# A change to a kernel

A Trainium2 kernel in raw Bass. Each change is traced through the code before it is run; then its result is given, and at the end why.

## The inputs

From the reference program:

~~~python
D_MODEL = 1024
BATCH = 1
SEQ = 1024
DEPTH = 1
BRANCH_WIDTH = D_MODEL // 2
HEAD_DIM = 64
N_BRANCH = 4
CONV_WIDTH_A = BRANCH_WIDTH
CONV_K = 3
NSA_HEADS = BRANCH_WIDTH // HEAD_DIM
NSA_KV_GROUPS = 2
NSA_REP = NSA_HEADS // NSA_KV_GROUPS
NSA_WIDTH = NSA_HEADS * HEAD_DIM
KV_WIDTH = NSA_KV_GROUPS * HEAD_DIM
CMP_BLOCK = 32
CMP_STRIDE = 16
SLC_BLOCK = 64
SLC_TOPN = 16
WIN = 512
Q_BLOCK = 128
NEG = -1e30
FORCE = 1e6
POOL_WINDOWS = (2, 4, 8, 16)
POOL_GROUPS = len(POOL_WINDOWS)
POOL_GROUP_DIM = BRANCH_WIDTH // POOL_GROUPS
POOL_WIDTH = BRANCH_WIDTH
SGU_CHUNK = 128
SGU_GROUPS = 4
SGU_WIDTH = BRANCH_WIDTH
SGU_GROUP_DIM = SGU_WIDTH // SGU_GROUPS
D_FF = 2816
FF_CONV_K = 3
RMS_EPS = 1e-6
IN_SPLITS = (CONV_WIDTH_A, CONV_WIDTH_A, CONV_WIDTH_A, NSA_WIDTH, 6 * KV_WIDTH, 3 * NSA_HEADS,
             POOL_WIDTH, 2 * SGU_WIDTH, N_BRANCH * D_MODEL)
N_IN = sum(IN_SPLITS)
kernel_name = 'hybrid_gated_parallel_mixer'
_drawn_inputs = setup_inputs
def setup_inputs(seed: int = 0) -> dict:
    key = jax.random.key(seed)
    k = jax.random.split(key, 20)
    f32 = jnp.float32
    nrm = lambda kk, shape: jax.random.normal(kk, shape, f32)
    L = DEPTH
    return {
        'x': nrm(k[0], (BATCH, SEQ, D_MODEL)),
        'norm1_g': 1.0 + 0.1 * nrm(k[1], (L, D_MODEL)),
        'w_in': nrm(k[2], (L, D_MODEL, N_IN)) * D_MODEL ** -0.5,
        'conv_a_w': nrm(k[3], (L, CONV_K, CONV_WIDTH_A)) * CONV_K ** -0.5,
        'qk_norm_g': 1.0 + 0.1 * nrm(k[4], (L, 4, HEAD_DIM)),
        'cmp_pe': 0.5 * nrm(k[5], (L, 2, CMP_BLOCK, HEAD_DIM)),
        'cmp_w1': nrm(k[6], (L, 2, CMP_BLOCK * HEAD_DIM, HEAD_DIM)) * (CMP_BLOCK * HEAD_DIM) ** -0.5,
        'cmp_w2': nrm(k[7], (L, 2, HEAD_DIM, HEAD_DIM)) * HEAD_DIM ** -0.5,
        'pool_w': nrm(k[8], (L, POOL_GROUPS, POOL_GROUP_DIM, POOL_GROUP_DIM)) * POOL_GROUP_DIM ** -0.5,
        'pool_scale': 1.0 + 0.1 * nrm(k[9], (L, POOL_WIDTH)),
        'sgu_norm_g': 1.0 + 0.1 * nrm(k[10], (L, SGU_WIDTH)),
        'sgu_w': nrm(k[11], (L, SGU_GROUPS, SGU_CHUNK, SGU_CHUNK)) * SGU_CHUNK ** -0.5,
        'sgu_b': 1.0 + 0.1 * nrm(k[12], (L, SGU_GROUPS, SGU_CHUNK)),
        'w_branch': nrm(k[13], (L, N_BRANCH, BRANCH_WIDTH, D_MODEL)) * BRANCH_WIDTH ** -0.5,
        'w_o': nrm(k[14], (L, D_MODEL, D_MODEL)) * D_MODEL ** -0.5,
        'norm2_g': 1.0 + 0.1 * nrm(k[15], (L, D_MODEL)),
        'w_up': nrm(k[16], (L, D_MODEL, 2 * D_FF)) * D_MODEL ** -0.5,
        'conv_ff_w': nrm(k[17], (L, FF_CONV_K, D_FF)) * FF_CONV_K ** -0.5,
        'w_down': nrm(k[18], (L, D_FF, D_MODEL)) * D_FF ** -0.5,
    }
def setup_inputs(seed=0):
    import zlib
    import numpy as np
    out = dict(_drawn_inputs(seed))
    spreads = {}
    factors = {'qk_norm_g': 8.0, 'sgu_norm_g': 2.76}
    for name, (base, spread) in spreads.items():
        noise = np.random.default_rng([zlib.crc32(name.encode()), seed]).standard_normal(out[name].shape)
        drawn = base * np.exp(spread * noise) if base else spread * noise
        out[name] = __import__('jax').numpy.asarray(drawn.astype(out[name].dtype))
    for name, factor in factors.items():
        out[name] = (out[name] * factor).astype(out[name].dtype)
    return out
~~~

## The kernel

This version passes the check below. Parts that the changes do not touch are left out, as marked.

~~~python
from contextlib import ExitStack
import numpy as np
import concourse.bass as bass
from concourse import mybir
ALU = mybir.AluOpType
ACT = mybir.ActivationFunctionType
F32 = mybir.dt.float32
F32R = mybir.dt.float32r
BF16 = mybir.dt.bfloat16
AX = mybir.AxisListType.X
P = 128
S = 1024
DM = 1024
BW = 512
HD = 64
GROUPS = 2
REP = 4
CMP_STRIDE = 16
CMP_BLOCK = 32
# ... lines 20 to 24 left out
TT = S // P
KT = DM // P
BK = BW // P
FT = D_FF // P
HALF = 512
NCMP = (S - CMP_BLOCK) // CMP_STRIDE + 1
CW = NCMP + 1
L16 = CMP_BLOCK // 2
# ... lines 33 to 39 left out
QW = REP * HD
GW = 3 * REP
PW = QW + 6 * HD + GW
SPLITS = 7
SPLIT_ORDER = (6, 0, 2, 3, 1, 4, 5)
# ... lines 45 to 47 left out
POOL_SPLITS = (4, 5)
SPLIT_DMAS = {c: 2 if 2 <= c < 6 else 1 for c in SPLIT_ORDER}
C_CA = 0
C_CF = C_CA + 3 * BK
C_PS = C_CF + 3 * FT
CHAN = C_PS + BK
DMA_SCRATCH = 2048
SBUF_BASE = 16512
SBUF_LOW = (DMA_SCRATCH - 16384) / 1024
KB = 1024
# ... lines 58 to 60 left out
class Chain:
    def __init__(self, eng, sem):
        self.eng, self.sem, self.n, self.base, self.at = eng, sem, 0, 0, 0
    def enter(self, i, per_turn):
        self.base, self.at, self.per_turn = i * per_turn, self.n, per_turn
# ... lines 66 to 73 left out
    def link(self, ins):
        self.mark(ins)
        self.wait()
STAGES = (("merge1", 16, 16), ("conv", 12, 12), ("merge0", 16, 16), ("v", 4, 0), ("pool", 4, 4), ("merge2", 16, 16),
          ("u", 4, 4), ("merge3", 16, 16), ("wo", 8, 0), ("ff", 0, 0))
PIECE = {name: sum(n for _, n, _ in STAGES[:i]) for i, (name, _, _) in enumerate(STAGES)}
CHUNK = {name: sum(n for _, _, n in STAGES[:i]) for i, (name, _, _) in enumerate(STAGES)}
# ... lines 81 to 99 stand in the diff
            tasks.append((i, "cmp", 0, CW, 1, g))
    return tasks
# ... lines 102 to 113 left out
def attention_slots(tasks):
# ... lines 115 to 117 left out
    last_unit = [first_unit[n] + tasks[n][4] - 1 for n in range(len(tasks))]
    slots, at = [], EARLY
    early = [(p,) + pieces[p] for p in range(EARLY)]
    for u in range(len(units) + LAG + 4):
        slot = dict(n=u, pieces=[], unit=None, values=None, turn=None, sum=None, final=None, evacuate=None)
# ... lines 123 to 143 left out
def build(nc, x, norm1_g, w_in, conv_a_w, qk_norm_g, cmp_pe, cmp_w1, cmp_w2, pool_w, pool_scale,
          sgu_norm_g, sgu_w, sgu_b, w_branch, w_o, norm2_g, w_up, conv_ff_w, w_down, out):
    tasks = attention_tasks()
    early, slots, last_unit, UNITS, PIECES = attention_slots(tasks)
# ... lines 148 to 155 left out
    with ExitStack() as ctx:
        def place(name, at_kb, shape, dt):
            return nc.alloc_sbuf_tensor_at(name, shape, dt, offset=SBUF_BASE + int(at_kb * KB))
        def sem(name):
            return ctx.enter_context(nc.semaphore(name))
# ... lines 161 to 167 left out
        w1 = place("w1", 72, [P, 2, L16, HD], F32)
# ... lines 169 to 171 left out
        wp_h = place("wp_h", 104, [P, KT, PW], F32R)
        wp_l = place("wp_l", 104 + KT * PW * 4 / KB, [P, KT, PW], F32R)
# ... lines 174 to 185 left out
        xn = place("xn", SBUF_LOW, [P, 2, DM], F32)
        norm1_b = place("norm1_b", SBUF_LOW + 8, [P, DM], F32)
        proj = place("proj", 186.125, [P, 2, PW], F32)
# ... lines 189 to 195 stand in the diff
        ring_h = place("ring_h", 104, [P, 2, 1024], F32R)
        ring_l = place("ring_l", 112, [P, 2, 1024], F32R)
# ... lines 198 to 252 left out
        def small(name, shape, dt=F32):
            n = int(np.prod(shape[1:])) * (2 if dt == BF16 else 4)
            t = place(name, cur[0], shape, dt)
            cur[0] += -(-n // 32) * 32 / KB
            assert cur[0] <= 207.8, cur[0]
            return t
        ident = small("ident", [P, P])
        identb = small("identb", [P, P], BF16)
        tri = small("tri", [P, P], BF16)
        wstart = small("wstart", [P, P], BF16)
        cmask = small("cmask", [P, TT, CW], BF16)
# ... lines 264 to 270 stand in the diff
        qa = small("qa", [P, 6])
        qr = small("qr", [P, 6])
        qy = small("qy", [P, 6])
        qt = small("qt", [P, 6])
# ... lines 275 to 290 stand in the diff
        const_loaded = sem("const_loaded")
        const2_loaded = sem("const2_loaded")
        w1_loaded = sem("w1_loaded")
        chan_turned = sem("chan_turned")
        chan_done = sem("chan_done")
# ... lines 296 to 300 left out
        xT_done = sem("xT_done")
# ... lines 302 to 309 left out
        wp_loaded = [sem(f"wp_loaded{c}") for c in range(SPLITS)]
        wph_pool = sem("wph_pool")
        wpl_pool = sem("wpl_pool")
        wph_done = sem("wph_done")
        wpl_done = sem("wpl_done")
        proj_done = sem("proj_done")
# ... lines 316 to 318 left out
        qn_done = sem("qn_done")
        qkh_done = sem("qkh_done")
        qkl_done = sem("qkl_done")
# ... lines 322 to 329 stand in the diff
        glog_done = sem("glog_done")
        gate_done = sem("gate_done")
# ... lines 332 to 335 left out
        s_done = sem("s_done")
# ... lines 337 to 414 left out
        dve_chain = sem("dve_chain")
        w_in_k = w_in[0].rearrange("(k p) n -> p k n", p=P)
        def wp_piece(t, c):
            if c < 2:
                return t[:, 4 * c:4 * c + 4, 0:QW]
            if c < 6:
                return t[:, 2 * (c - 2):2 * (c - 2) + 2, QW:QW + 6 * HD]
            return t[:, :, QW + 6 * HD:PW]
        def raw_piece(g, c):
            if c < 2:
                return raw[:, c, 0:4 * QW].rearrange("p (k n) -> p k n", k=4)
            if c < 6:
                return kv_raw[g][:, c - 2, :].rearrange("p (k n) -> p k n", k=2)
            return graw[:, :, :]
# ... lines 429 to 439 left out
        def turned_heads(T):
            return (2, 6, 7, P) if T == LAST else (4, 5, 6, 0)
# ... lines 442 to 448 stand in the diff
            b = first_bank + 2 * (t % 2)
# ... lines 450 to 465 left out
        def _(sp):
            def load_x(t):
                sp.dma_start(x_in[:, t, :], x[0, t * P:(t + 1) * P, :]).then_inc(x_loaded[t], 16)
            def projection_weights(g, c):
                if c < 2:
                    sp.dma_start(raw_piece(g, c), w_in_k[:, 4 * c:4 * c + 4,
                            COL_Q + g * QW:COL_Q + (g + 1) * QW]).then_inc(wp_loaded[c], 16)
                elif c < 6:
                    for k in range(2):
                        sp.dma_start(kv_columns(g, c, k), kv_source(g, c, k)).then_inc(wp_loaded[c], 16)
                else:
                    sp.dma_start(graw[:, :, :], w_in_k[:, :,
                            COL_GATE + g * GW:COL_GATE + (g + 1) * GW]).then_inc(wp_loaded[c], 16)
# ... lines 479 to 486 left out
            load_x(2)
# ... lines 488 to 496 stand in the diff
            sp.wait_ge(sq_done, JUNK)
            load_x(TT - 1)
            sp.wait_ge(xn_done, 4)
            for j in range(2):
                for half in range(2):
                    rows = cmp_w1[0, j, half * L16 * HD:(half + 1) * L16 * HD, :]
                    sp.dma_start(w1[half * HD:(half + 1) * HD, j, :, :],
                                  rows.rearrange("(l d) e -> d l e", d=HD)).then_inc(w1_loaded, 16)
            sp.wait_ge(wpl_done, SPLITS - len(POOL_SPLITS))
# ... lines 506 to 512 stand in the diff
                sp.dma_start(dst, src).then_inc(piece_loaded[slot], 16)
            def ring_piece(slot, k=KT):
                return raw[:, slot, 0:k * P].rearrange("p (k n) -> p k n", k=k)
            def load_merge(b, turn, m0):
# ... lines 517 to 519 left out
                for a in range(2):
                    load(turn * 4 + (m0 + 2 * a), 0, ring_piece(0), w_in_k[:, :, bass.ds(g0[a], P)])
# ... lines 522 to 528 stand in the diff
                col = (BW, 2 * BW, 0)[c % 3] + (c // 3) * P
# ... lines 530 to 590 left out
        def _(pool):
            nc.gpsimd.memset(ident[:, :], 0.0).then_inc(consts_made, 1)
# ... lines 593 to 604 left out
            nc.gpsimd.affine_select(out=cmask[:, :, :], in_=cmask[:, :, :], compare_op=ALU.is_ge, fill=NEG,
                                    base=1 - CMP_BLOCK, pattern=[[P, TT], [-CMP_STRIDE, CW]],
                                    channel_multiplier=1).then_inc(consts_made, 1)
            nc.gpsimd.affine_select(out=any31[:, :], in_=any31[:, :], compare_op=ALU.is_ge, fill=0.0,
# ... lines 609 to 624 stand in the diff
                    pool.wait_ge(both_done, both_at[n] + 1)
                if n >= MAXIMA:
                    pool.wait_ge(s_done, last_unit[n - MAXIMA] + 1)
# ... lines 628 to 630 left out
            pool.wait_ge(proj_done, NTILES)
            make_shift(0)
            for slot in slots:
                for at, n, *_ in slot["pieces"]:
                    if at + 1 == piece_end[n]:
                        make_shift(n)
                if slot["sum"] is not None:
                    i = slot["sum"]
                    pool.wait_ge(gated, 3 * i + 3)
                    o = [o_gated[:, (3 * i + b) % 4, :] for b in range(3)]
                    nc.gpsimd.tensor_tensor(o[0], o[0], o[1], ALU.add).then_inc(pool_chain, 1)
                    pool.wait_ge(pool_chain, i + 1)
                    nc.gpsimd.tensor_tensor(o[0], o[0], o[2], ALU.add).then_inc(summed, 1)
            pool.wait_ge(ol_done, NTILES)
# ... lines 645 to 670 left out
            with pool.Fori(0, SEVENS) as t:
# ... lines 672 to 676 left out
                nc.gpsimd.tensor_tensor(s1, raw_block[2], raw_block[3], ALU.add).then_inc(side_done, 1)
# ... lines 678 to 684 left out
        def _(act):
# ... lines 686 to 699 left out
            def high_x(t, half):
                act.wait_ge(xT_done if half else xT_first, t + 1)
                nc.scalar.activation(actT_h[:, 4 * half:4 * half + 4, t * P:(t + 1) * P], x_half(t, half),
                                     ACT.Copy).then_inc(xh_done if half else xh_first, 1)
            def high_weights(g, c):
                act.wait_ge(wp_loaded[c], (g + 1) * 16 * SPLIT_DMAS[c])
                if g:
                    act.wait_ge(*((wp_half, 1) if c in (0, 2, 3) else (proj_done, TT)))
                nc.scalar.activation(wp_piece(wp_h, c), raw_piece(g, c), ACT.Copy).then_inc(wph_done, 1)
# ... lines 709 to 723 left out
            def evacuate_transposes(T):
                g, t = divmod(T, TT)
                act.wait_ge(qkT_done, T + 1)
# ... lines 727 to 733 left out
                nc.scalar.activation(kcT[0:HD, :, t * P:(t + 1) * P], kc[0:HD, :, :], ACT.Copy)
# ... lines 735 to 746 stand in the diff
                nc.scalar.activation(xa[0:NCMP, 0, 1:2], xa[0:NCMP, 0, 0:1], ACT.Sqrt).then_inc(compress_act, 1)
            def compressed_keys(g, step):
                act.wait_ge(compress_pe, step)
                nc.scalar.activation(kcAB[g][:, :, 0:NCMP], bank[:, compress_bank(g), 384:384 + 2 * CW].rearrange(
                    "p (a n) -> p a n", a=2)[:, :, 0:NCMP], ACT.Copy).then_inc(compress_act, 1)
# ... lines 752 to 757 stand in the diff
            def heads_root(T):
                act.wait_ge(qa_done, T + 1)
                nc.scalar.activation(qr[:, :], qa[:, :], ACT.Sqrt).then_inc(qr_done, 1)
            def high_heads(T):
                g, t = divmod(T, TT)
                after(act, qkT_done, 0, T - 1)
                act.wait_ge(qn_done, T + 1)
                d = dup[:, T % 2, :, :]
                nc.scalar.activation(d[:, 0:REP, 0:HD].bitcast(F32R), qkn[:, 0:REP, :], ACT.Copy)
                kd = d[:, 4:8, :].rearrange("p (t a) (u d) -> p t a u d", a=2, u=2)
                for ty in range(2):
# ... lines 769 to 820 stand in the diff
                    nr = CW if tasks[n][1] == "cmp" else P
                    act.wait_ge(s_done, u + 1)
# ... lines 823 to 826 left out
                    nc.scalar.activation(pT_h[0:nr, u % RING, :], pT[0:nr, u % RING, :], ACT.Copy).then_inc(pth_done, 1)
                if slot["evacuate"] is not None:
                    n = slot["evacuate"]
                    act.wait_ge(pv_done, last_unit[n] + 1)
                    after(act, turned, 0, n - 1)
                    nc.scalar.activation(oT[:, n % 2, :], bank[0:HD + 1, 5 + n % 2, :], ACT.Copy).then_inc(evac_done, 1)
# ... lines 833 to 839 stand in the diff
            def high(m, slot, dst, src):
                act.wait_ge(piece_loaded[slot], (m // 2) * 16 + 16 if isinstance(m, int) else m)
                nc.scalar.activation(dst, src, ACT.Copy).then_inc(ph_done, 1)
            def high_ring(turn, per, m, c, slot, k=KT):
                act.wait_ge(piece_loaded[slot], turn * (per // 2 * 16) + (m // 2 * 16 + 16))
                act.wait_ge(mm_done, turn * per + (c + 1))
                nc.scalar.activation(ring_h[:, slot, 0:k * P], raw[:, slot, 0:k * P], ACT.Copy).then_inc(ph_done, 1)
            def merge(b, turn, m0, c0, t0, last=False, beside=None, beside_at=0):
                sig = sig_0 if b == 0 else sig_all
                for a in range(2):
                    for p in (2 * a, 2 * a + 1):
# ... lines 851 to 853 left out
                        if p == 2 * a:
# ... lines 855 to 858 left out
                            nc.scalar.activation(sig[:, a, :], flat[:, p * 1024:(p + 1) * 1024],
                                    ACT.Sigmoid).then_inc(sig_done, 1)
# ... lines 861 to 863 left out
            for c in range(3 * BK):
# ... lines 865 to 867 left out
                if c % 3 == 0:
# ... lines 869 to 871 left out
                    nc.scalar.activation(conv_c[:, q % 2, :], flat[:, (ck_ % 4) * 1024:(ck_ % 4 + 1) * 1024],
                            ACT.Copy).then_inc(convc_done, 1)
                if c % 3 == 2:
                    act.wait_ge(freed, 4 + ck_ + 1)
                    nc.scalar.activation(outb_h[:, q, :], conv_o[:, q % 2, :], ACT.Copy).then_inc(obh_done, 1)
# ... lines 877 to 1081 left out
        def _(dve):
            ch = Chain(dve, dve_chain)
# ... lines 1084 to 1099 left out
            def value_ones(g, zero):
                for a, one in ((v_h[g], 1.0), (v_l[g], 0.0)):
                    ch.link(nc.vector.tensor_scalar(a[:, :, :, HD:HD + 1],
                                                    zero[:, 0:2 * TT].rearrange("p (a t) -> p a t", a=2).unsqueeze(3),
                                                    0.0, one, ALU.mult, ALU.add))
# ... lines 1105 to 1123 left out
            def low_weights(g, c):
                order = SECOND_ORDER if g else SPLIT_ORDER
                dve.wait_ge(wph_done, g * (SPLITS - len(POOL_SPLITS)) + order.index(c) + 1)
                nc.vector.tensor_tensor(wp_piece(wp_l, c), raw_piece(g, c), wp_piece(wp_h, c).bitcast(F32),
                                        ALU.subtract).then_inc(wpl_done, 1)
# ... lines 1129 to 1159 left out
            def heads_inverse(T):
                inverse_root(qa[:, :], qr[:, :], qy[:, :], qt[:, :], 6, qr_done, T + 1)
            def evacuate_keys(T):
                g, t = divmod(T, TT)
                dve.wait_ge(qkT_done, T + 1)
                nc.vector.tensor_copy(kAB[g][:, :, t * P:(t + 1) * P],
                                      bank[:, turned_heads(T)[1], :].rearrange("p (a n) -> p a n", a=4)).then_inc(evk_done, 1)
            def heads_normed(T):
                pr = proj[:, T % 2, :]
                q = pr[:, 0:QW].rearrange("p (r d) -> p r d", d=HD)
                k = pr[:, QW:QW + 6 * HD].rearrange("p (t d) -> p t d", d=HD)[:, 2:6:2, :]
                nc.vector.tensor_tensor(qkn[:, 0:4, :], q, qy[:, 0:4].unsqueeze(2).broadcast_to([P, 4, HD]),
                        ALU.mult)
                ch.link(nc.vector.tensor_tensor(qkn[:, 4:6, :], k,
                        qy[:, 4:6].unsqueeze(2).broadcast_to([P, 2, HD]), ALU.mult))
                nc.vector.tensor_tensor(qkn[:, 0:4, :], qkn[:, 0:4, :],
                        gains[:, 0:1, :].broadcast_to([P, 4, HD]), ALU.mult)
                nc.vector.tensor_tensor(qkn[:, 4:6, :], qkn[:, 4:6, :], gains[:, 2:4, :],
                        ALU.mult).then_inc(qn_done, 1)
            def low_heads(T):
# ... lines 1180 to 1189 left out
                nc.vector.tensor_tensor(v_l[g][:, :, t, 0:HD], kv[:, 3:6:2, :], v_h[g][:, :, t, 0:HD].bitcast(F32),
                                        ALU.subtract).then_inc(qkl_done, 1)
            def row_maximum(at, n, r0, heads, c, w):
# ... lines 1193 to 1196 left out
                                        AX, ALU.max, negate=True).then_inc(max_done, 1)
                if at + 1 == piece_end[n] and n in wide:
# ... lines 1199 to 1204 stand in the diff
                    dve.wait_ge(const2_loaded, 16)
                    ch.link(nc.vector.tensor_scalar(gains[:, 0, :], gains[:, 0, :], HD ** -0.5, None, ALU.mult))
# ... lines 1207 to 1211 left out
                if T + 2 < TT:
                    low_x(T + 2, 0)
# ... lines 1214 to 1241 stand in the diff
                dve.wait_ge(compress_pe, step)
                b = compress_bank(g)
# ... lines 1244 to 1249 left out
                nc.vector.tensor_scalar(xa[0:NCMP, 0, 0:1], xa[0:NCMP, 0, 3:4], 1.0 / HD, EPS, ALU.mult,
                        ALU.add).then_inc(compress_dve, 1)
            def compressed_norm(g, rooted, step=0):
                inverse_root(xa[0:NCMP, 0, 0:1], xa[0:NCMP, 0, 1:2], xa[0:NCMP, 0, 2:3], xa[0:NCMP, 0, 3:4], 1, compress_act, rooted)
                ch.link(nc.vector.tensor_scalar(ck[0:NCMP, :], ck[0:NCMP, :], xa[0:NCMP, 0, 2:3], None, ALU.mult))
                ch.link(nc.vector.tensor_tensor(ck[0:NCMP, :], ck[0:NCMP, :], gains[0:NCMP, 1, :], ALU.mult))
                if step:
                    dve.wait_ge(compress_pe, step)
                twice = ck[0:NCMP, :].unsqueeze(1).broadcast_to([NCMP, 2, HD])
                ch.link(nc.vector.tensor_copy(ckd[0:NCMP, 0, :, :].bitcast(F32R), twice))
                nc.vector.tensor_tensor(ckd[0:NCMP, 1, :, :], twice, ckd[0:NCMP, 0, :, :],
                        ALU.subtract).then_inc(compress_dve, 1)
            dve.wait_ge(proj_done, NTILES)
            nc.vector.tensor_scalar(ones[:, :], ident[:, :], 0.0, 1.0, ALU.mult, ALU.add)
            compressed_pads(0)
# ... lines 1265 to 1273 stand in the diff
                nc.vector.tensor_tensor(pT_l[0:nr, u % RING, :], pT[0:nr, u % RING, :],
                                        pT_h[0:nr, u % RING, :].bitcast(F32), ALU.subtract).then_inc(ptl_done, 1)
            last = None
            for slot in slots:
                for piece in slot["pieces"]:
                    row_maximum(*piece)
# ... lines 1280 to 1294 stand in the diff
                    if n == 0:
                        dve.wait_ge(gate_done, 1)
# ... lines 1297 to 1306 left out
                    nc.vector.tensor_tensor(o_gated[:, n % 4, :].rearrange("p (r d) -> p r d", r=REP), o[:, :, 0:HD],
                                            wgt[:, :].unsqueeze(2).broadcast_to([P, REP,
                                                    HD]), ALU.mult).then_inc(gated, 1)
# ... lines 1310 to 1316 stand in the diff
            def low(turn, per, m, dst, src, hi):
                dve.wait_ge(ph_done, turn * per + (m + 1))
                nc.vector.tensor_tensor(dst, src, hi.bitcast(F32), ALU.subtract).then_inc(pl_done, 1)
# ... lines 1320 to 1322 left out
            def merge(b, turn, m0, c0, t0, last=False, beside=None, beside_at=0):
                sig = sig_0 if b == 0 else sig_all
                for a in range(2):
# ... lines 1326 to 1339 left out
                    else:
                        nc.vector.tensor_tensor(dst, dst, sig[:, a, :], ALU.add).then_inc(acc_done, 1)
# ... lines 1342 to 1595 left out
            def seven(u, last=False):
# ... lines 1597 to 1630 left out
                nc.vector.tensor_tensor(ffd[:, :], ffd[:, :], bank[:, 1, :], ALU.add).then_inc(other_done, 1)
# ... lines 1632 to 1653 left out
        def _(pe):
            pe.wait_ge(consts_made, 12)
            def turn_x(t, half):
# ... lines 1657 to 1665 left out
                ins.then_inc(xT_done if half else xT_first, 1)
            for t in range(2):
                for half in range(2):
# ... lines 1669 to 1674 stand in the diff
                    pe.wait_ge(chan_done, 1)
# ... lines 1676 to 1679 left out
                ins.then_inc(qkT_done, 1)
# ... lines 1681 to 1701 left out
            def rows(at, n, r0, heads, c, w):
# ... lines 1703 to 1706 left out
                else:
                    b = at % 2
                    after(pe, max_done, 0, max(at - 1, EARLY))
                    if at < EARLY + 2:
                        pe.wait_ge(pcopy_done, LAST)
# ... lines 1712 to 1726 left out
            for T in range(NTILES):
# ... lines 1728 to 1732 left out
                for k in range(KT):
                    if T >= 2 and k == 2:
# ... lines 1735 to 1751 stand in the diff
                    nc.tensor.matmul(B, xh, wp_h[:, k, QW:PW], start=first, stop=False)
                    nc.tensor.matmul(A, xh, wp_l[:, k, 0:QW], start=False, stop=False)
                    nc.tensor.matmul(B, xh, wp_l[:, k, QW:PW], start=False, stop=False)
                    nc.tensor.matmul(A, xl, wp_h[:, k, 0:QW], start=False, stop=last)
                    ins = nc.tensor.matmul(B, xl, wp_h[:, k, QW:PW], start=False, stop=last)
                    if T == TT - 1 and k == 3:
# ... lines 1758 to 1780 stand in the diff
            transposes(LAST - 1)
            def scores(u, n, j):
# ... lines 1783 to 1801 left out
                nc.tensor.matmul(o, ones[:, 0:nr], shift[:, n % MAXIMA, :, :], start=False,
                        stop=True).then_inc(s_done, 1)
            def values(u, n, j):
# ... lines 1805 to 1813 left out
                o = bank[0:HD + 1, 5 + n % 2, :]
# ... lines 1815 to 1826 stand in the diff
                if slot["n"] == KEYS_0 + 2:
                    pe.wait_ge(compress_act, 3)
                if slot["n"] == HEADS_LAST:
                    transposes(LAST)
# ... lines 1831 to 1844 stand in the diff
                if slot["n"] == 0:
                    pe.wait_ge(pcopy_done, NTILES)
# ... lines 1847 to 1867 left out
            pe.wait_ge(ol_done, NTILES)
# ... lines 1869 to 2106 left out
~~~

## The check

Each version is built for the chip and then run in the instruction-level simulator with its race detector on. The run must end, and the outputs must be finite and agree with the reference within bounds. A version can fail by a data race, a semaphore race, a deadlock, NaN or inf, wrong values, a read of memory that it has not written, or a refusal by the build. The simulator fills memory that was never written with NaN and refuses most reads of bytes that still belong to an earlier tile.

## Change 1, to the kernel above

~~~diff
--- before.py
+++ after.py
@@ -81,19 +81,19 @@
 def after(eng, semaphore, base, n):
     if n > 0:
         eng.wait_ge(semaphore, base + n)
-TILE_ORDER = list(range(TT - 1, -1, -1))
+TILE_ORDER = [list(range(TT - 1, -1, -1)), list(range(TT))]
 NTILES = GROUPS * TT
 EARLY = 8
-EARLY_TILE = NTILES - 1 - EARLY // 2
+EARLY_TILE = NTILES - EARLY // 2
 LAST = NTILES - 1
-KEYS_0 = 2
-HEADS_LAST = 5
-COMPRESS_FILL = {6: (0, 1), 7: (2, 3)}
-SECOND_1, VALUES_1, ROOT_1, KEYS_1 = 9, 10, 12, 14
+KEYS_0 = 3
+HIGH_LAST, HEADS_LAST = 4, 6
+COMPRESS_FILL = {7: (0,), 8: (1,), 9: (2,), 10: (3,)}
+SILU_1, SECOND_1, VALUES_1, ROOT_1, KEYS_1 = 11, 12, 12, 14, 16
 def attention_tasks():
     tasks = []
     for g in range(GROUPS):
-        for i in TILE_ORDER:
+        for i in TILE_ORDER[g]:
             first = max(0, i - WIN // P)
             tasks.append((i, "slc", 0, (i + 1) * P, i + 1, g))
             tasks.append((i, "win", first * P, (i + 1 - first) * P, i + 1 - first, g))
@@ -189,7 +189,8 @@
         dup = place("dup", 191.25, [P, 2, 10, P], F32)
         qkn = place("qkn", 201.25, [P, 6, HD], F32)
         ones = place("ones", 186.25, [P, P], F32R)
-        h1 = [place(f"h1{g}", SBUF_LOW + 12.125 + 0.5 * g, [HD, 2, CW], F32) for g in range(GROUPS)]
+        h1 = [place(f"h1{g}", at, [HD, 2, CW], F32) for g, at in enumerate((SBUF_LOW + 12.125, 197.5))]
+        pe_rows = place("pe_rows", SBUF_LOW + 12.625, [P, 2, 2, HD], F32)
         ck = place("ck", 187, [CW, HD], F32)
         ck2 = place("ck2", 187.25, [CW, HD], F32)
         ckd = place("ckd", 187.5, [CW, 2, 2, HD], F32)
@@ -264,7 +265,7 @@
         gains = small("gains", [P, 4, HD])
         chan = small("chan", [P, CHAN])
         graw = small("graw", [P, KT, GW])
-        glog = [small("glog0", [P, TT, GW]), place("glog1", SBUF_LOW + 13.25, [P, TT, GW], F32)]
+        glog = [small("glog0", [P, TT, GW]), place("glog1", SBUF_LOW + 13.625, [P, TT, GW], F32)]
         any31 = small("any31", [P, 1])
         ssq = small("ssq", [P, TT])
         xa = small("xa", [P, 2, 4])
@@ -275,16 +276,13 @@
         nmx = small("nmx", [P, MAXIMA, 2, REP])
         wgt = small("wgt", [P, REP])
         wtmp = small("wtmp", [P, REP])
-        peT = small("peT", [P, 2, L16])
-        cbias = small("cbias", [HD, 2])
         kcAB = [place(f"kcAB{g}", at, [P, 2, CW], F32R) for g, at in enumerate((140, 196.25))]
         va = place("va", 202.25, [P, 4, TT], F32)
         vc_h = [place(f"vc_h{g}", at, [CW, HD + 1], F32R) for g, at in enumerate((144.75, 196.75))]
         vc_l = [place(f"vc_l{g}", at, [CW, HD + 1], F32R) for g, at in enumerate((145.03125, 197.03125))]
         w2 = place("w2", 145.375, [HD, 2, HD], F32)
         zc = place("zc", 186.25, [P, 2 * CW], F32)
-        chan_rows = place("chan_rows", SBUF_LOW + 12, [CHAN, P], F32)
-        pe_rows = place("pe_rows", SBUF_LOW + 12.5, [2 * L16, P], F32)
+        chan_rows = place("chan_rows", SBUF_LOW + 12.125, [CHAN, P], F32)
         bank = ctx.enter_context(nc.psum_tensor("bank", [P, 8, HALF], F32))
         flat = bank[:, :, :].rearrange("p b n -> p (b n)")
         x_loaded = [sem(f"x_loaded{t}") for t in range(TT)]
@@ -322,8 +320,8 @@
         qkT_done = sem("qkT_done")
         evq_done = sem("evq_done")
         evk_done = sem("evk_done")
-        cbias_mm = sem("cbias_mm")
-        cbias_done = sem("cbias_done")
+        pe_loaded = sem("pe_loaded")
+        placed_done = sem("placed_done")
         compress_pe = sem("compress_pe")
         compress_act = sem("compress_act")
         compress_dve = sem("compress_dve")
@@ -442,7 +440,7 @@
         def compress_bank(g):
             return 2 if g else 7
         def unit_of_tile(g, t):
-            return last_unit[3 * (g * TT + TILE_ORDER.index(t)) + 2]
+            return last_unit[3 * (g * TT + TILE_ORDER[g].index(t)) + 2]
         def wo_low(k):
             return wo_l0[:, k, :] if k < 2 else wo_l2[:, k - 2, :]
         def turned_tile(first_bank, t):
@@ -488,9 +486,9 @@
             for at, src, n in ((C_CA, conv_a_w[0].rearrange("j c -> (j c)"), 3 * BK),
                                (C_CF, conv_ff_w[0].rearrange("j c -> (j c)"), 3 * FT), (C_PS, pool_scale[0], BK)):
                 sp.dma_start(chan_rows[at:at + n, :], src.rearrange("(k p) -> k p", p=P)).then_inc(const_loaded, 16)
-            for j in range(2):
-                sp.dma_start(pe_rows[j * L16:(j + 1) * L16, :].rearrange("l (h d) -> l h d", h=2),
-                             cmp_pe[0, j].rearrange("(h l) d -> l h d", h=2)).then_inc(const_loaded, 16)
+            for b in range(P // L16):
+                sp.dma_start(pe_rows[b * L16:(b + 1) * L16, :, :, :],
+                             cmp_pe[0].rearrange("j (h l) d -> l j h d", h=2)).then_inc(pe_loaded, 16)
             for t in range(3, TT - 1):
                 load_x(t)
             sp.dma_start(w2[:, :, :], cmp_w2[0].rearrange("j d e -> d j e")).then_inc(const2_loaded, 16)
@@ -506,7 +504,7 @@
             sp.wait_ge(xn_done, TT)
             for c in SECOND_ORDER:
                 projection_weights(1, c)
-            sp.wait_ge(wpl_done, GROUPS * (SPLITS - len(POOL_SPLITS)))
+            sp.wait_ge(wpl_done, GROUPS * SPLITS - len(POOL_SPLITS))
             def load(m, slot, dst, src):
                 sp.wait_ge(pl_done, m + 1)
                 sp.sem_inc(passed, 1)
@@ -522,7 +520,7 @@
                     load(turn * 4 + (m0 + 2 * a + 1), 1, ring_piece(1, BK), wb[:, :, bass.ds(y0[a], P)])
             def sp_value(v):
                 return v if isinstance(v, int) else sp.snap(v)
-            sp.wait_ge(s_done, unit_of_tile(1, 2) + 1)
+            sp.wait_ge(s_done, unit_of_tile(1, 5) + 1)
             with sp.Fori(0, KT // 2) as t:
                 load_merge(1, t, PIECE["merge1"])
             for c in range(3 * BK):
@@ -609,16 +607,24 @@
                                     base=1 - CMP_BLOCK, pattern=[[0, 1]], channel_multiplier=1).then_inc(consts_made, 1)
             pool.wait_ge(consts_made, 11)
             nc.gpsimd.tensor_copy(identb[:, :], ident[:, :]).then_inc(consts_made, 1)
-            for g in range(GROUPS):
-                if g:
-                    pool.wait_ge(proj_done, g * TT)
-                for m, c in enumerate(POOL_SPLITS):
-                    pool.wait_ge(wp_loaded[c], (g + 1) * 16 * SPLIT_DMAS[c])
-                    nc.gpsimd.tensor_copy(wp_piece(wp_h, c), raw_piece(g, c)).then_inc(wph_pool, 1)
-                for m, c in enumerate(POOL_SPLITS):
-                    pool.wait_ge(wph_pool, g * len(POOL_SPLITS) + m + 1)
-                    nc.gpsimd.tensor_tensor(wp_piece(wp_l, c), raw_piece(g, c), wp_piece(wp_h, c).bitcast(F32),
-                                            ALU.subtract).then_inc(wpl_pool, 1)
+            def place_added(T):
+                pool.wait_ge(qn_done, T + 1)
+                after(pool, qkT_done, 0, T - 1)
+                if T == 0:
+                    pool.wait_ge(pe_loaded, 16 * (P // L16))
+                raw_heads = proj[:, T % 2, QW:QW + 2 * HD].rearrange("p (j d) -> p j d", d=HD)
+                nc.gpsimd.tensor_tensor(dup[:, T % 2, 8:10, :].rearrange("p j (h d) -> p j h d", h=2),
+                                        raw_heads.unsqueeze(2).broadcast_to([P, 2, 2, HD]), pe_rows[:, :, :, :],
+                                        ALU.add).then_inc(placed_done, 1)
+            for m, c in enumerate(POOL_SPLITS):
+                pool.wait_ge(wp_loaded[c], 16 * SPLIT_DMAS[c])
+                nc.gpsimd.tensor_copy(wp_piece(wp_h, c), raw_piece(0, c)).then_inc(wph_pool, 1)
+            for m, c in enumerate(POOL_SPLITS):
+                pool.wait_ge(wph_pool, m + 1)
+                nc.gpsimd.tensor_tensor(wp_piece(wp_l, c), raw_piece(0, c), wp_piece(wp_h, c).bitcast(F32),
+                                        ALU.subtract).then_inc(wpl_pool, 1)
+            for T in range(NTILES):
+                place_added(T)
             def make_shift(n):
                 pool.wait_ge(max_done, piece_end[n])
                 if tasks[n][3] > HALF:
@@ -735,12 +741,11 @@
                 lo = CMP_STRIDE if t == 0 else 0
                 nc.scalar.activation(kcT[HD:P, :, t * P + lo - CMP_STRIDE:(t + 1) * P - CMP_STRIDE],
                                      kc[HD:P, :, lo:P], ACT.Copy).then_inc(evq_done, 1)
-            def compressed_silu(g, step):
+            def compressed_sigmoid(g, step):
                 act.wait_ge(compress_pe, step)
-                act.wait_ge(cbias_done, 1)
                 for j in range(2):
-                    ins = nc.scalar.activation(h1[g][:, j, 0:NCMP], bank[0:HD, compress_bank(g), j * HD:j * HD + NCMP], ACT.Silu,
-                                               bias=cbias[:, j:j + 1])
+                    ins = nc.scalar.activation(h1[g][:, j, 0:NCMP], bank[0:HD, compress_bank(g), j * HD:j * HD + NCMP],
+                                               ACT.Sigmoid)
                 ins.then_inc(compress_act, 1)
             def compressed_root(step):
                 act.wait_ge(compress_dve, step)
@@ -752,6 +757,7 @@
             def projected(T):
                 act.wait_ge(proj_done, T + 1)
                 after(act, qkl_done, 0, T - 1)
+                after(act, placed_done, 0, T - 1)
                 nc.scalar.activation(proj[:, T % 2, 0:QW], bank[:, 2 * (T % 2), 0:QW], ACT.Copy)
                 nc.scalar.activation(proj[:, T % 2, QW:PW], bank[:, 2 * (T % 2) + 1, 0:PW - QW],
                                      ACT.Copy).then_inc(pcopy_done, 1)
@@ -769,52 +775,50 @@
                     nc.scalar.activation(kd[:, ty, 0, :, :].bitcast(F32R),
                                          qkn[:, 4 + ty, :].unsqueeze(1).broadcast_to([P, 2, HD]), ACT.Copy)
                 pv = proj[:, T % 2, QW:QW + 6 * HD].rearrange("p (t d) -> p t d", d=HD)
-                cd = d[:, 8:10, :].rearrange("p t (u d) -> p t u d", u=2)
-                nc.scalar.activation(cd, pv[:, 0:2, :].unsqueeze(2).broadcast_to([P, 2, 2, HD]), ACT.Copy)
                 nc.scalar.activation(v_h[g][:, :, t, 0:HD], pv[:, 3:6:2, :], ACT.Copy).then_inc(qkh_done, 1)
             for T in range(LAST):
                 g, t = divmod(T, TT)
                 if T == TT - 1:
-                    high_weights(1, 6)
-                    high_weights(1, 1)
+                    for c in (6, 1, 4, 5):
+                        high_weights(1, c)
                 projected(T)
                 heads_root(T)
                 if T >= 1:
                     evacuate_transposes(T - 1)
                 if T == TT + 2:
-                    compressed_silu(0, 1)
+                    compressed_sigmoid(0, 1)
                 if T + 2 < TT:
                     high_x(T + 2, 0)
                 if T + 3 < TT:
                     input_squares(T + 3)
+                if T == TT - 2:
+                    for c in (0, 2, 3):
+                        high_weights(1, c)
                 high_heads(T)
                 if T + 2 < TT:
                     high_x(T + 2, 1)
                 if T + 3 < TT:
                     input_root(T + 3)
-                if T == TT - 2:
-                    for c in (0, 2, 3):
-                        high_weights(1, c)
             projected(LAST)
             evacuate_transposes(LAST - 1)
-            compressed_root(1)
+            compressed_root(2)
             heads_root(LAST)
             for slot in slots:
-                if slot["n"] == 2:
+                if slot["n"] == HIGH_LAST:
                     high_heads(LAST)
                 if slot["n"] == KEYS_0 + 1:
                     compressed_keys(0, 3)
                 if slot["n"] == HEADS_LAST:
                     evacuate_transposes(LAST)
-                if slot["n"] == SECOND_1 - 1:
-                    compressed_silu(1, 4)
+                if slot["n"] == SILU_1:
+                    compressed_sigmoid(1, 4)
                     act.wait_ge(glog_done, NTILES)
                     for g in range(GROUPS):
                         ins = nc.scalar.activation(glog[g][:, :, :], glog[g][:, :, :], ACT.Sigmoid)
                     ins.then_inc(gate_done, 1)
-                if slot["n"] == ROOT_1 - 1:
-                    compressed_root(3)
-                if slot["n"] == KEYS_1:
+                if slot["n"] == ROOT_1:
+                    compressed_root(5)
+                if slot["n"] == KEYS_1 + 1:
                     compressed_keys(1, 6)
                 if slot["unit"]:
                     u, n, j = slot["unit"]
@@ -833,7 +837,7 @@
                 if slot["final"] is not None:
                     i = slot["final"]
                     act.wait_ge(final_done, i + 1)
-                    q0 = TILE_ORDER[i % TT] * P
+                    q0 = TILE_ORDER[i // TT][i % TT] * P
                     nc.scalar.activation(outg_h[i // TT][:, :, q0:q0 + P],
                                          bank[:, 2, 0:2 * P].rearrange("p (b n) -> p b n", b=2), ACT.Copy).then_inc(oh_done, 1)
             act.wait_ge(pv_done, UNITS)
@@ -1199,6 +1203,10 @@
                     dve.wait_ge(max_done, at + 1)
                     nc.vector.tensor_tensor(nmx[:, n % MAXIMA, 0, :], nmx[:, n % MAXIMA, 0, :],
                                             nmx[:, n % MAXIMA, 1, :], ALU.min).then_inc(both_done, 1)
+            def compressed_silu(g, rooted):
+                dve.wait_ge(compress_act, rooted)
+                a = bank[0:HD, compress_bank(g), 0:2 * HD].rearrange("p (j n) -> p j n", j=2)[:, :, 0:NCMP]
+                nc.vector.tensor_tensor(h1[g][:, :, 0:NCMP], h1[g][:, :, 0:NCMP], a, ALU.mult).then_inc(compress_dve, 1)
             for T in range(LAST):
                 heads_squares(T)
                 if T == 0:
@@ -1214,28 +1222,28 @@
                 heads_normed(T)
                 if T == 0:
                     dve.wait_ge(chan_turned, 1)
-                    ch.link(nc.vector.tensor_copy(chan[:, :], bank[:, 6, 0:CHAN]))
-                    nc.vector.tensor_copy(peT[:, :, :], bank[:, 6, CHAN:CHAN + 2 * L16].rearrange("p (j l) -> p j l",
-                            j=2)).then_inc(chan_done, 1)
+                    nc.vector.tensor_copy(chan[:, :], bank[:, 6, 0:CHAN]).then_inc(chan_done, 1)
                 if T + 3 < TT:
                     input_mean(T + 3)
-                if EARLY_TILE <= T + 1 < LAST:
+                if T == TT - 2:
+                    dve.wait_ge(xT_done, TT)
+                    value_ones(1, ident)
+                    for c in (0, 2, 3):
+                        low_weights(1, c)
+                if EARLY_TILE <= T + 1 <= LAST:
                     row_maximum(*early[2 * (T + 1 - EARLY_TILE)])
                 low_heads(T)
-                if EARLY_TILE <= T + 1 < LAST:
+                if EARLY_TILE <= T + 1 <= LAST:
                     row_maximum(*early[2 * (T + 1 - EARLY_TILE) + 1])
+                if T == TT + 2:
+                    compressed_silu(0, 1)
                 if T + 2 < TT:
                     low_x(T + 2, 1)
                 if T + 3 < TT:
                     input_inverse(T + 3)
                 if T == TT - 2:
-                    dve.wait_ge(xT_done, TT)
-                    value_ones(1, ident)
-                    for c in (0, 2, 3, 6, 1):
+                    for c in (6, 1, 4, 5):
                         low_weights(1, c)
-                if T == TT - 1:
-                    dve.wait_ge(cbias_mm, 1)
-                    nc.vector.tensor_copy(cbias[:, :], bank[0:HD, 7, 0:128:64]).then_inc(cbias_done, 1)
             def compressed_pads(g):
                 nc.vector.tensor_scalar(kcAB[g][:, :, NCMP:CW], ident[:, 0:2].unsqueeze(2), 0.0, None, ALU.mult)
             def compressed_values(g, step):
@@ -1265,9 +1273,6 @@
             compressed_values(0, 2)
             heads_squares(LAST)
             evacuate_keys(LAST - 1)
-            compressed_norm(0, 2)
-            heads_inverse(LAST)
-            heads_normed(LAST)
             def low_part(u, n, j):
                 dve.wait_ge(pth_done, u + 1)
                 nr = CW if tasks[n][1] == "cmp" else P
@@ -1280,15 +1285,23 @@
                 if last:
                     low_part(*last)
                 last = slot["unit"]
+                if slot["n"] == 0:
+                    compressed_norm(0, 2)
+                if slot["n"] == 1:
+                    heads_inverse(LAST)
                 if slot["n"] == 2:
+                    heads_normed(LAST)
+                if slot["n"] == HIGH_LAST:
                     low_heads(LAST)
                 if slot["n"] == HEADS_LAST:
                     evacuate_keys(LAST)
                     pad_compressed(1, ident)
                     compressed_pads(1)
-                if slot["n"] == VALUES_1:
+                if slot["n"] == SILU_1 + 1:
+                    compressed_silu(1, 4)
+                if slot["n"] == VALUES_1 + 1:
                     compressed_values(1, 5)
-                if slot["n"] == ROOT_1:
+                if slot["n"] == ROOT_1 + 1:
                     compressed_norm(1, 5, 3)
                 if slot["turn"] is not None:
                     n = slot["turn"]
@@ -1310,7 +1323,7 @@
                 if slot["final"] is not None:
                     i = slot["final"]
                     dve.wait_ge(oh_done, i + 1)
-                    q0 = TILE_ORDER[i % TT] * P
+                    q0 = TILE_ORDER[i // TT][i % TT] * P
                     nc.vector.tensor_tensor(outg_l[i // TT][:, :, q0:q0 + P],
                                             bank[:, 2, 0:2 * P].rearrange("p (b n) -> p b n", b=2),
                                             outg_h[i // TT][:, :, q0:q0 + P].bitcast(F32), ALU.subtract).then_inc(ol_done, 1)
@@ -1669,6 +1682,7 @@
                     turn_x(t, half)
             def transposes(T):
                 pe.wait_ge(qkl_done, T + 1)
+                pe.wait_ge(placed_done, T + 1)
                 after(pe, evq_done, 0, T)
                 after(pe, evk_done, 0, T)
                 if T == 0:
@@ -1735,17 +1749,19 @@
                         transposes(T - 2)
                     if k == 4 and 1 <= T < TT - 1:
                         turn_x(T + 1, 0)
-                    if EARLY_TILE <= T < LAST and k in (3, 6):
+                    if T >= EARLY_TILE and k in (3, 6):
                         if T == EARLY_TILE and k == 3:
-                            pe.wait_ge(compress_act, 1)
+                            pe.wait_ge(compress_dve, 1)
                         rows(*early[2 * (T - EARLY_TILE) + (k == 6)])
                     if g == 0 and k in (0, 4):
                         pe.wait_ge(xl_done if k else xl_first, t + 1)
                     if t == 0 and k in (0, 2, 4):
-                        ready = {0: 4, 2: 4, 4: 5} if g else {0: 3, 2: 4, 4: 5}
+                        ready = {0: 4, 2: 4, 4: 6} if g else {0: 3, 2: 4, 4: 5}
                         pe.wait_ge(wpl_done, g * (SPLITS - len(POOL_SPLITS)) + ready[k])
-                    if t == 0 and k in (4, 6):
-                        pe.wait_ge(wpl_pool, g * len(POOL_SPLITS) + {4: 1, 6: 2}[k])
+                    if T == 0 and k in (4, 6):
+                        pe.wait_ge(wpl_pool, {4: 1, 6: 2}[k])
+                    if T == TT and k == 6:
+                        pe.wait_ge(wpl_done, GROUPS * SPLITS - len(POOL_SPLITS))
                     xh, xl = (a[:, k, t * P:(t + 1) * P] for a in (actT_h, actT_l))
                     first, last = k == 0, k == KT - 1
                     nc.tensor.matmul(A, xh, wp_h[:, k, 0:QW], start=first, stop=False)
@@ -1758,23 +1774,14 @@
                         ins.then_inc(wp_half, 1)
                 ins.then_inc(proj_done, 1)
                 if T == 0:
-                    pe.wait_ge(const_loaded, 16 * 5)
-                    nc.tensor.transpose(bank[:, 6, 0:CHAN], chan_rows[:, :], ident[0:CHAN, 0:CHAN])
-                    nc.tensor.transpose(bank[:, 6, CHAN:CHAN + 2 * L16], pe_rows[:, :],
-                            ident[0:2 * L16, 0:2 * L16]).then_inc(chan_turned, 1)
+                    pe.wait_ge(const_loaded, 16 * 3)
+                    nc.tensor.transpose(bank[:, 6, 0:CHAN], chan_rows[:, :], ident[0:CHAN, 0:CHAN]).then_inc(chan_turned, 1)
                 if 1 <= T < TT - 1:
                     turn_x(T + 1, 1)
-                if T == TT - 1:
+                if T == TT + 1:
+                    pe.wait_ge(evq_done, TT)
                     pe.wait_ge(xl_done, TT)
                     pe.wait_ge(w1_loaded, 16 * 4)
-                    for j in range(2):
-                        for l in range(L16):
-                            ins = nc.tensor.matmul(bank[0:HD, 7, 64 * j:1 + 64 * j], w1[:, j, l, :],
-                                                   peT[:, j, l:l + 1], start=l == 0, stop=l == L16 - 1)
-                    ins.then_inc(cbias_mm, 1)
-                if T == TT + 1:
-                    pe.wait_ge(evq_done, TT)
-                    pe.wait_ge(cbias_done, 1)
                     compress_first(0, (0, 1, 2, 3))
             pe.wait_ge(max_done, EARLY)
             compress_second(0)
@@ -1815,12 +1822,12 @@
                 nc.tensor.matmul(o, vh, pT_h[0:nr, u % RING, :], start=j == 0, stop=False)
                 nc.tensor.matmul(o, vh, pT_l[0:nr, u % RING, :], start=False, stop=False)
                 nc.tensor.matmul(o, vl, pT_h[0:nr, u % RING, :], start=False, stop=j == blocks - 1).then_inc(pv_done, 1)
-            pe.wait_ge(compress_dve, 1)
+            pe.wait_ge(compress_dve, 2)
             for slot in slots:
                 if slot["n"] == 1:
                     pe.wait_ge(evq_done, LAST)
                 if slot["n"] == KEYS_0:
-                    pe.wait_ge(compress_dve, 2)
+                    pe.wait_ge(compress_dve, 3)
                     compress_turn(0)
                 if slot["n"] == LAG:
                     pe.wait_ge(evk_done, LAST)
@@ -1831,14 +1838,15 @@
                 if slot["n"] in COMPRESS_FILL:
                     pe.wait_ge(evq_done, NTILES)
                     compress_first(1, COMPRESS_FILL[slot["n"]])
-                if slot["n"] == SECOND_1:
+                if slot["n"] == 10:
                     pe.wait_ge(evk_done, NTILES)
-                    pe.wait_ge(compress_act, 4)
+                if slot["n"] == SECOND_1 + 1:
+                    pe.wait_ge(compress_dve, 4)
                     compress_second(1)
-                if slot["n"] == ROOT_1 + 1:
-                    pe.wait_ge(compress_dve, 4)
+                if slot["n"] == ROOT_1 + 2:
+                    pe.wait_ge(compress_dve, 6)
                     compress_turn(1)
-                if slot["n"] == KEYS_1 + 1:
+                if slot["n"] == KEYS_1 + 2:
                     pe.wait_ge(compress_act, 6)
                 for piece in slot["pieces"]:
                     rows(*piece)
~~~

### Trace

1. The diff, in order.
- Constants: `TILE_ORDER` becomes one list per group, with group 1 ascending. `EARLY_TILE` goes from 11 to 12. `KEYS_0` is 3, `HIGH_LAST, HEADS_LAST = 4, 6`, and the `COMPRESS_FILL` and `*_1` slots move.
- SBUF: `h1[1]` goes to 197.5, `pe_rows` becomes [P,2,2,HD], and `glog1` and `chan_rows` shift. `peT` and `cbias` are dropped.
- Semaphores: `pe_loaded` and `placed_done` replace the `cbias` pair.
- SP: eight `pe_rows` loads, plus changed waits on `wpl_done` and `s_done`.
- Pool: new `place_added(T)` for all 16 tiles. Group 1 weight pieces 4 and 5 leave Pool.
- ACT: Sigmoid replaces Silu, the `cd` copy is removed, `high_weights` moves, and the slots are renumbered.
- DVE: new `compressed_silu`. `compressed_norm(0)`, `heads_inverse(LAST)` and `heads_normed(LAST)` move into slots 0, 1 and 2.
- PE: waits on `placed_done`, the bias matmuls are gone, and compress waits are renumbered.

2. Placement. `SBUF_LOW` = (2048-16384)/1024 = -14. `chan_rows` covers -1.875 to -1.375, and `h1[0]` covers the same bytes. `chan_rows` is read by a PE transpose at T=0, while `h1[0]` is written after `compress_pe` 1, a later PE instruction, and matmuls complete in program order. `pe_rows` takes 1024 bytes, -1.375 to -0.375, and `glog1` takes 384 bytes, -0.375 to 0. Among the printed buffers these are disjoint. `h1[1]` at 197.5 to 198 lies in `dup` slot 1 (196.25 to 201.25), last read by `transposes(LAST)` in slot 6. It is written in slot 11 behind `compress_pe` 4, whose matmuls follow on PE.

3. `pe_loaded`: P // L16 = 8 DMAs of 16 give 128, and Pool waits for 16*8 = 128. `const_loaded` now has three DMAs and PE waits for 48. Both are full counts.

4. Weight counts. Group 0 gives `wpl_done` 5 and group 1 gives 7, total 12 = 2*7-2, which is what SP and PE (T=8, k=6) await. `SECOND_ORDER` is left out; 0,2,3,6,1,4,5 would match the ACT and DVE loops. PE at T=8, k=4 waits 5+6 = 11, which covers piece 4, and k=6 waits 12.

5. Can the moved `high_weights(1, 0/2/3)` before `high_heads(6)` lock up? It waits `wp_half` 1, raised by PE at T=7, k=3. Before that PE needs `transposes(5)`, hence `qkl_done` 6 and `placed_done` 6, both from tile 5 work. ACT's own tile 6 has already passed `evacuate_transposes(5)`. PE's T=7 does not need `high_heads(6)` by k=3, so this advances.

6. Compress counters. `compress_dve`: silu(0) 1, values(0) 2, norm(0) 3, silu(1) 4, values(1) 5, norm(1) 6. PE waits 1, 2, 3, 4 and 6 in those roles, and ACT's `compressed_root(2)` and `(5)` follow values. `compress_act`: sigmoid 1, root 2, keys 3, sigmoid 4, root 5, keys 6. `compressed_norm` waits 2 and 5. The numbers agree. In `compressed_silu` one input is SBUF `h1` and one PSUM, which VectorE may take.

7. `place_added` operands: `proj`, `pe_rows` and `dup` are all SBUF, so Pool may use them. Is its read of `proj` protected from later writers? ACT's `projected(T)` waits `placed_done` T-1, which covers tile T-2, the previous user of the slot. But slot 0 is also overlaid by `ck` (187 to 187.25) and `ck2` (187.25 to 187.5). Tile 14's raw heads are columns 256 to 383 of slot 0, 187.125 to 187.625. DVE runs `compressed_values(0, 2)` after `proj_done` 16 and `compress_pe` 2. `compress_second(0)` precedes `transposes(LAST - 1)`, the first instruction to await `placed_done` 15. No printed wait puts tile 14's Pool read before those writes. This stands as a likely unordered pair.

8. Can Pool finish its loop? `for T in range(NTILES): place_added(T)` includes T=15, which begins with `pool.wait_ge(qn_done, 16)`. Only after that loop come `pool.wait_ge(proj_done, NTILES)` and `make_shift(0)`. The 16th `qn_done` comes from `heads_normed(LAST)`, now inside DVE's `if slot["n"] == 2:`.

9. What must DVE pass to reach it?
- Slot 0: `last` is None, then `last = slot["unit"]`, and `compressed_norm(0, 2)` runs.
- Slot 1: before any head work comes `if last: low_part(*last)`, with last a nonempty tuple for unit 0. `low_part` starts with `dve.wait_ge(pth_done, u + 1)`, so `pth_done` 1.
- Slot 2: the same for unit 1, then `heads_normed(LAST)`.
The filling of `slot["unit"]` is left out. Slots run to `len(units) + LAG + 4` with the index named `u`, so unit u in slot u is the natural reading.

10. Who raises `pth_done` 1? ACT does, in the unit branch after `act.wait_ge(s_done, u + 1)`. `s_done` 1 is put on PE's matmul of `ones` by `shift[:, n % MAXIMA, :, :]`, for n=0. `shift` slot 0 is made by Pool's `make_shift(0)`. The wait inside `scores` is left out, but the operand has no other visible producer.

11. The ring closes: Pool at `place_added(15)` needs `qn_done` 16. DVE in slot 1 needs `pth_done` 1. ACT needs `s_done` 1. PE needs the shift of task 0, and Pool has not reached it. Could another `qn_done` increment help? Each `heads_normed` increments once, and tiles 0 to 14 give 15. Before the change `heads_normed(LAST)` stood ahead of the slot loop and Pool had no such wait. Nothing in the printed lines breaks the ring.

12. Other places, briefly. `pcopy_done` in slot 0 comes from `projected(LAST)`, which waits `placed_done` 14 and is met. The reindexed `TILE_ORDER[i // TT][i % TT]` is consistent on ACT and DVE. The early pieces are eight over tiles 12 to 15, with `row_maximum` shifted to `<= LAST`, so `max_done` reaches 8.

13. Weighing. The cycle among Pool, DVE, ACT and PE holds on every schedule, at the first attention unit. The `ck` overlay against Pool's tile 14 read comes slightly earlier in program order and may be reported instead, but rests on unprinted stores. The forecast is a hang at the start of the attention slots.

Verdict before the run: it deadlocks (chance of passing: 5 in 100).

### Result

The version failed with a data race.

~~~text
RaceCondition: Single-core race (core 0)
WRITE(ck_95) without proper synchronization with prior op READ(proj_88) which is Pool instruction #36, but this WRITE is only synchronized with Pool instructions through #35.
Prior Instruction I-719 :  PL TensorTensor wait:S[qkT_done]>=13 out=[dt.float32@dup_89_set+1024:[[2560, 128], [1, 256]]] in=[dt.float32@proj_88_set+256:[[1304, 128], [64, 2], [0, 2], [1, 64]], dt.float32@pe_rows_94_set:[[256, 128], [1, 256]]] op=AluOpType.add  update:S[placed_done]++1
Current Instruction I-4027 : DVE TensorCopy wait:S[compress_pe]>=2 out=[dt.float32@ck_95_set:[[64, 63], [1, 64]]] in=[dt.float32@bank_set+3840:[[4096, 63], [1, 64]]]  update:S[dve_chain]++1
~~~

## Trying a fix

Step 7 found this race: Pool's #36, I-719, is tile 14's read of `proj`; DVE's I-4027 writes `ck` after `compress_pe` 2 alone. DVE must await `placed_done` 15. The ring of steps 8 to 11 remains behind it, so `place_added(LAST)` must follow `make_shift(0)`.

~~~diff
--- before.py
+++ after.py
@@ -624,5 +624,5 @@
                 nc.gpsimd.tensor_tensor(wp_piece(wp_l, c), raw_piece(0, c), wp_piece(wp_h, c).bitcast(F32),
                                         ALU.subtract).then_inc(wpl_pool, 1)
-            for T in range(NTILES):
+            for T in range(LAST):
                 place_added(T)
             def make_shift(n):
@@ -638,4 +638,6 @@
             make_shift(0)
             for slot in slots:
+                if slot["n"] == HIGH_LAST:
+                    place_added(LAST)
                 for at, n, *_ in slot["pieces"]:
                     if at + 1 == piece_end[n]:
@@ -1269,4 +1271,5 @@
                         ALU.subtract).then_inc(compress_dve, 1)
             dve.wait_ge(proj_done, NTILES)
+            dve.wait_ge(placed_done, LAST)
             nc.vector.tensor_scalar(ones[:, :], ident[:, :], 0.0, 1.0, ALU.mult, ALU.add)
             compressed_pads(0)
~~~

`placed_done` 15 needs only `qn_done` 15 and `qkT_done` 13, both raised before DVE's wait can block them. Pool now makes shift 0 first, and places tile 15 at slot 4, after DVE's slot 2 and ahead of PE's `transposes(LAST)` in slot 6. The risks are a shift in Pool's slots 0 to 3 that waits for a late `s_done`, and another overlay among left-out buffers. Neither is visible in the printed lines, so a pass is more likely than not. Chance of passing: 77 in 100.

The patched version passed the check.

The pass confirms the wait before `ck`; no run tested the Pool hunks alone, and the patched version was not run on a chip. It cures the race, but standing before `ones` and `compressed_pads(0)` the wait also holds DVE work that overwrites none of Pool's read. "alone": `proj_done` 16 is awaited too. "needs only": also `pe_loaded` 128 and the weights. "must await": a wait for `qkT_done` 15, which PE raises only after `placed_done` 15, would also order the write. "must follow": `heads_normed(LAST)` before the slots also breaks the ring.

## Why change 1 failed

Bytes of a buffer may be overlaid only when the last read of them on each engine is ordered before the overlay's first write to them, here by a wait for that read or for something ordered after it. The rule comes from the message and the code; the Trainium skill's architecture page says the engines run in parallel, ordered only by semaphores. Before the change ACT copied these heads ahead of `qkh_done`, likely awaited in `low_heads`. A chip could be harmed: a late Pool read would take `ck` values into tile 14's compressed heads.

The trace in hindsight. The wrong step is 13, which put the hang first and discounted the race because it "rests on unprinted stores". The racing store is indeed in the left-out lines of `compressed_values(0, 2)`. The printed store to `ck` in `compressed_norm(0, 2)` is ordered, because `evacuate_keys(LAST - 1)` before it waits for `qkT_done` 15, which PE raises only after `placed_done` 15. But `compressed_norm` scales `ck` in place, so `ck` has to be filled earlier, and step 7 had rightly placed that fill. That call stands before the slot loop, so the unordered write is met before the `low_part` of slot 1 where step 9 places DVE's block. A detector that tracks synchronisation reports it even when Pool happened to read in time, so that the cycle "holds on every schedule" was no reason to rank the race lower.

The failing run did not reach the ring of steps 8 to 11. The printed lines support it, with the wait inside `scores` and the filling of `slot["unit"]` left out, and the patched version does not have it: Pool's loop stops at `range(LAST)` and tile 15 is placed in slot 4. The counts in steps 3, 4 and 6 recount correctly.

To carry over. When a read of a reused buffer moves to another engine, find what orders that engine's last read of the shared bytes before every overlay's first write to them, be it a direct wait or a chain through another engine. When such an unordered write and the read both come ahead of a suspected hang, each in its own engine's program order, rank the race first.
